# A change to a kernel

A Trainium2 kernel in Tile. Each change is traced through the code before it is run; then its result is given, and at the end why.

## The inputs

From the reference program:

~~~python
D_MODEL = 1024
BATCH = 1
SEQ = 512
DEPTH = 2
N_MIXERS = 4
EXPAND = 2
D_INNER = EXPAND * D_MODEL
EPS = 1e-6
SSD_HEAD_DIM = 64
SSD_HEADS = D_INNER // SSD_HEAD_DIM
SSD_GROUPS = 8
SSD_HPG = SSD_HEADS // SSD_GROUPS
SSD_STATE = 128
SSD_CONV = 5
SSD_CHUNK = 128
SSD_CONV_DIM = D_INNER + 2 * SSD_GROUPS * SSD_STATE
SSD_PROJ = D_INNER + SSD_CONV_DIM + 2 * SSD_HEADS
GLA_HEADS = 4
GLA_DK = D_MODEL // 2 // GLA_HEADS
GLA_DV = D_INNER // GLA_HEADS
GLA_RANK = 16
GLA_NORMALIZER = 16.0
GLA_CHUNK = 64
GLA_QK = GLA_HEADS * GLA_DK
GLA_PROJ = 2 * GLA_QK + 2 * D_INNER + 2 * GLA_RANK
HY_ORDER = 2
HY_SHORT = 3
HY_EMB = 33
HY_BANDS = (HY_EMB - 1) // 2
HY_FFN = 64
HY_INNER = 2
HY_FAST_PCT = 0.3
HY_SLOW_PCT = 1.5
HY_TARGET = 1e-2
HY_PROJ = (HY_ORDER + 2) * D_INNER
HY_FILT = 2 * HY_ORDER * D_INNER
ML_HEADS = 4
ML_DH = D_INNER // ML_HEADS
ML_DK = ML_DH // 2
ML_CONV = 5
ML_CHUNK = 64
ML_PROJ = 3 * D_INNER + 4 * ML_HEADS
DEPTH_2 = 1
CONV_CH = D_MODEL // 2
def setup_inputs(seed=0):
    out = dict(first_inputs(seed))
    for name, value in second_inputs(seed + 1).items():
        if name != "x":
            out[name + "_2"] = value
    return out
def setup_inputs(seed=0):
    import zlib
    import numpy as np
    out = dict(_drawn_inputs(seed))
    spreads = {}
    factors = {'ssd_d': 5.594,
     'ssd_gnorm': 3.005,
     'gla_norm': 3.199,
     'gla_b_gate': 8.0,
     'gla_onorm': 6.421,
     'norm_mix_g_2': 6.617,
     'conv_b_2': 4.364,
     'conv_ln_g_2': 7.59,
     'conv_ln_b_2': 8.0,
     'q_norm_g_2': 8.0,
     'kv_norm_g_2': 8.0,
     'norm_xattn_g_2': 8.0,
     'norm_mem_g_2': 8.0,
     'norm_mlp_g_2': 10.12,
     'final_norm_g_2': 7.969}
    for name, (base, spread) in spreads.items():
        noise = np.random.default_rng([zlib.crc32(name.encode()), seed]).standard_normal(out[name].shape)
        drawn = base * np.exp(spread * noise) if base else spread * noise
        out[name] = jnp.asarray(drawn.astype(out[name].dtype))
    for name, factor in factors.items():
        out[name] = (out[name] * factor).astype(out[name].dtype)
    return out
~~~

## The kernel

This version passes the check below. Parts that the changes do not touch are left out, as marked.

~~~python
import math
import numpy as np
from contextlib import ExitStack, contextmanager
import concourse.bass as bass
import concourse.tile as tile
from concourse import mybir
from concourse.masks import make_identity
from concourse._compat import with_exitstack
F32 = mybir.dt.float32
F32R = mybir.dt.float32r
I32 = mybir.dt.int32
U32 = mybir.dt.uint32
AF = mybir.ActivationFunctionType
ALU = mybir.AluOpType
PSUM = bass.MemoryType.PSUM
DRAM = bass.MemoryType.DRAM
P = 128
S = 512
NT = 4
D = 1024
KD = 8
EPS = 1e-6
BIG = 1.0e30
EARLY = 60
WSP = 4
PMM = 3
class Cols:
    def __init__(self, kb, items):
        self.kb = kb
        self.at = {}
        rows = 0
        for name, ap, n in items:
            self.at[name] = rows
            rows += n
        nt = (rows + P - 1) // P
        self.cols = kb.const.tile([P, nt * P], F32, name="cols")
        self.todo = [[] for _ in range(nt)]
        for name, ap, n in items:
            r = self.at[name]
            d = 0
            while d < n:
                t, o = divmod(r + d, P)
                m = min(n - d, P - o)
                self.todo[t].append((o, m, ap[d : d + m]))
                d += m
    def load(self, tiles=None):
        nc, kb = self.kb.nc, self.kb
        for t, parts in enumerate(self.todo):
            if tiles is not None and t not in tiles:
                continue
            raw = kb.act.tile([P, P], F32, tag="colraw", name="colraw", bufs=2)
            used = max(o + m for o, m, _ in parts)
            for o, m, ap in parts:
                nc.scalar.dma_start(raw[o : o + m], ap)
            ps = kb.psc.tile([P, P], F32, tag="sc", name="colps")
            nc.tensor.transpose(ps[:, :used], raw[:used], kb.ident[:used, :used])
            nc.scalar.copy(self.cols[:, t * P : t * P + used], ps[:, :used])
    def __call__(self, name, i=0):
        c = self.at[name] + i
        return self.cols[:, c : c + 1]
class KB:
    def __init__(self, ctx, tc, I, out):
        self.tc, self.nc, self.I, self.out = tc, tc.nc, I, out
        nc = self.nc
        pool = lambda name, bufs, **k: ctx.enter_context(tc.tile_pool(name=name, bufs=bufs, **k))
        self.const = pool("const", 1)
        self.wraw = pool("wraw", 2)
        self.wsp = pool("wsp", WSP)
        self.act = pool("act", 1)
        self.pmm = pool("pmm", PMM, space=PSUM)
        self.psc = pool("psc", 8 - PMM, space=PSUM)
        self.dram = pool("dram", 1, space=DRAM)
        self.ident = self.const.tile([P, P], F32, name="ident")
        make_identity(nc, self.ident)
        self.ones = self.const.tile([P, P], F32, name="ones")
        nc.gpsimd.memset(self.ones, 1.0)
        self.mhalf = self.const.tile([P, 8], F32, name="mhalf")
        nc.gpsimd.memset(self.mhalf, -0.5)
        self.hT = self.const.tile([P, KD, S], F32, name="hT")
        self.uh = self.const.tile([P, KD, S], F32R, name="uh")
        self.ul = self.const.tile([P, KD, S], F32R, name="ul")
    def chunk_mask(self, pool):
        nc = self.nc
        m = pool.tile([P, S], F32, name="chmask")
        nc.gpsimd.memset(m, 1.0)
        nc.gpsimd.memset(m.rearrange("p (c l) -> p c l", l=P)[:, :, 0:1], 0.0)
        return m
    def early(self):
        return self.tc.high_priority(offset=EARLY)
    @contextmanager
    def later(self, n):
        self.tc.cur_priority += n
        yield
        self.tc.cur_priority -= n
    def load_w(self, src, k):
        raw = self.wraw.tile([P, 2048], F32, tag="w", name="wraw")
        n = src.shape[1]
        v = raw[:, : k * n].rearrange("p (k n) -> p k n", n=n)
        with self.early():
            self.nc.sync.dma_start(v, src.rearrange("(k p) n -> p k n", p=P))
        return v
    def split(self, v):
        nc = self.nc
        k, n = v.shape[1], v.shape[2]
        hi = self.wsp.tile([P, 1024], F32R, tag="wh", name="whi")[:, : k * n].rearrange("p (k n) -> p k n", n=n)
        lo = self.wsp.tile([P, 1024], F32R, tag="wl", name="wlo")[:, : k * n].rearrange("p (k n) -> p k n", n=n)
        with self.early():
            nc.scalar.copy(hi, v)
            nc.vector.tensor_tensor(out=lo, in0=v, in1=hi.bitcast(F32), op=ALU.subtract)
        return hi, lo
    def mm3(self, out, ah, al, bh, bl, start, stop):
        nc = self.nc
        nc.tensor.matmul(out, lhsT=ah, rhs=bh, start=start, stop=False)
        nc.tensor.matmul(out, lhsT=ah, rhs=bl, start=False, stop=False)
        nc.tensor.matmul(out, lhsT=al, rhs=bh, start=False, stop=stop)
    def chan(self, W, c0, m, emit, xh=None, xl=None, k=KD):
# ... lines 117 to 120 left out
        for i0 in range(0, m, per):
# ... lines 122 to 124 left out
            for j0 in range(0, g, step):
                gg = min(step, g - j0)
                hi, lo = self.split(raw[:, :, j0 * P : (j0 + gg) * P])
                for j in range(gg):
                    ps = self.pmm.tile([P, S], F32, tag="mm", name="mmps")
# ... lines 130 to 133 left out
    def tok(self, W, c0, emit, xh=None, xl=None, k=KD, width=256):
# ... lines 135 to 142 left out
        for t in range(nt):
            ps = self.pmm.tile([P, S], F32, tag="mm", name="mmps")
# ... lines 145 to 149 left out
    def hilo(self, hi, lo, src, scale):
        nc = self.nc
        nc.scalar.activation(hi, src, AF.Copy, scale=scale) if not isinstance(scale, float) or scale != 1.0 else nc.scalar.copy(hi, src)
        if isinstance(scale, float) and scale == 1.0:
            nc.vector.tensor_tensor(out=lo, in0=src, in1=hi.bitcast(F32), op=ALU.subtract)
        else:
            nc.vector.scalar_tensor_tensor(out=lo, in0=src, scalar=scale, in1=hi.bitcast(F32),
                                           op0=ALU.mult, op1=ALU.subtract)
    def sums(self, acc):
        nc = self.nc
        n = acc.shape[1] // P
        ps = self.psc.tile([P, NT, 2], F32, tag="sc", name="stps")
        for j in range(n):
            nc.tensor.matmul(ps[:, j, 0:1], lhsT=acc[:, j * P : (j + 1) * P], rhs=self.ones[:, 0:1], start=True, stop=True)
        return ps[:, :n, 0]
    def power(self, dst, src):
        self.nc.gpsimd.tensor_tensor(out=dst, in0=src, in1=self.mhalf[:, : src.shape[1]], op=ALU.pow)
    def rstd_from_sums(self, acc, width, name):
        nc = self.nc
        sm = self.sums(acc)
        n = sm.shape[1]
        ms = self.act.tile([P, n], F32, tag="ms", name="ms", bufs=2)
        nc.vector.tensor_scalar(out=ms, in0=sm, scalar1=1.0 / width, scalar2=EPS, op0=ALU.mult, op1=ALU.add)
        rs = self.const.tile([P, n], F32, name=name)
        self.power(rs, ms)
        return rs
    def row_bcast(self, rs, dst):
        nc = self.nc
        n = rs.shape[1]
        ps = self.psc.tile([P, S], F32, tag="sc", name="rbps")
        for j in range(n):
            nc.tensor.matmul(ps[:, j * P : (j + 1) * P], lhsT=rs[:, j : j + 1].to_broadcast([P, P]), rhs=self.ident,
                             start=True, stop=True)
        nc.scalar.copy(dst, ps[:, : n * P])
    def squares(self, src, acc, first, scale=1.0):
        nc = self.nc
        if first:
            nc.scalar.activation(acc, src, AF.Square, scale=scale)
        else:
            sq = self.act.tile([P, S], F32, tag="sq", name="sq")
            nc.scalar.activation(sq, src, AF.Square, scale=scale)
            nc.vector.tensor_tensor(out=acc, in0=acc, in1=sq, op=ALU.add)
    def norm(self, gname, name):
        acc = self.act.tile([P, S], F32, tag="nacc", name="nacc", bufs=2)
        for k in range(KD):
            self.squares(self.hT[:, k, :], acc, k == 0)
            self.hilo(self.uh[:, k, :], self.ul[:, k, :], self.hT[:, k, :], self.cols(gname, k))
        rs = self.rstd_from_sums(acc, D, name)
        R = self.const.tile([P, S], F32, tag="R", name="R")
        self.row_bcast(rs, R)
        rh = self.const.tile([P, NT], F32, name=name + "h")
        self.nc.vector.tensor_scalar(out=rh, in0=rs, scalar1=0.5, scalar2=None, op0=ALU.mult)
        return rs, rh, R
    def load_x(self, x, gname):
        nc = self.nc
        xr = x.rearrange("(t p) d -> t p d", p=P)
        st = self.const.tile([P, 3, NT], F32, name="xstat")
        xt, xs = [], []
        for t in range(NT):
            a = self.wsp.tile([P, D], F32, tag="wh", name="xt")
            nc.sync.dma_start(a, xr[t])
            xt.append(a)
        for t in range(NT):
            b = self.wsp.tile([P, D], F32, tag="wl", name="xs")
            nc.scalar.activation(b, xt[t], AF.Square, accum_out=st[:, 0, t : t + 1])
            nc.vector.tensor_scalar(out=st[:, 1, t : t + 1], in0=st[:, 0, t : t + 1], scalar1=1.0 / D, scalar2=EPS,
                                    op0=ALU.mult, op1=ALU.add)
            nc.gpsimd.tensor_tensor(out=st[:, 2, t : t + 1], in0=st[:, 1, t : t + 1], in1=self.mhalf[:, 0:1], op=ALU.pow)
            nc.vector.tensor_scalar(out=b, in0=xt[t], scalar1=st[:, 2, t : t + 1], scalar2=None, op0=ALU.mult)
            xs.append(b)
        for k in range(KD):
            ps = self.psc.tile([P, S], F32, tag="sc", name="xps")
            for t in range(NT):
                nc.tensor.transpose(ps[:, t * P : (t + 1) * P], xs[t][:, k * P : (k + 1) * P], self.ident)
            self.hilo(self.uh[:, k, :], self.ul[:, k, :], ps, self.cols(gname, k))
        for k in range(KD):
            ps = self.psc.tile([P, S], F32, tag="sc", name="xps")
            for t in range(NT):
                nc.tensor.transpose(ps[:, t * P : (t + 1) * P], xt[t][:, k * P : (k + 1) * P], self.ident)
            nc.scalar.copy(self.hT[:, k, :], ps)
    def out_proj(self, W, r0, parts):
        nc = self.nc
        ks = [(h, l, i) for h, l in parts for i in range(h.shape[1])]
        k = len(ks)
        per = 2048 // (k * P)
        for i0 in range(0, KD, per):
            raw = self.load_w(W[r0 : r0 + k * P, i0 * P : (i0 + per) * P], k)
            step = 1024 // (k * P)
            for j0 in range(0, per, step):
                hi, lo = self.split(raw[:, :, j0 * P : (j0 + step) * P])
                for j in range(step):
                    m = i0 + j0 + j
                    ps = self.pmm.tile([P, S], F32, tag="mm", name="ops")
                    for kk, (yh, yl, i) in enumerate(ks):
                        self.mm3(ps, hi[:, kk, j * P : (j + 1) * P], lo[:, kk, j * P : (j + 1) * P],
                                 yh[:, i, :], yl[:, i, :], kk == 0, kk == k - 1)
                    nc.vector.tensor_tensor(out=self.hT[:, m, :], in0=ps, in1=self.hT[:, m, :], op=ALU.add)
class SSD:
    G = 8
    def __init__(self, kb):
        self.kb = kb
        self.nc = kb.nc
        I = kb.I
        self.W = I["ssd_w_in"][0]
        self.Wo = I["ssd_w_out"][0]
    def prepare(self, ctx):
        kb, nc = self.kb, self.nc
        pool = lambda name, bufs, **k: ctx.enter_context(kb.tc.tile_pool(name=name, bufs=bufs, **k))
        self.p1 = pool("ssd1", 1)
        self.p2 = pool("ssd2", 2)
        c = self.p1
        self.chmask = kb.chunk_mask(c)
        n = 160 + 32
        self.cw = c.tile([P, n], F32, name="cw")
        a = kb.cols.at["ssd_conv_w"]
        nc.vector.tensor_scalar(out=self.cw, in0=kb.cols.cols[:, a : a + n], scalar1=0.5, scalar2=None, op0=ALU.mult)
    def steps(self):
        kb, nc, I = self.kb, self.nc, self.kb.I
        c = self.p1
        hb = c.tile([64, 2], F32, name="hb")
        nc.scalar.dma_start(hb[:, 0:1], I["ssd_dt_bias"][0].rearrange("d h -> (d h)").unsqueeze(1))
        nc.scalar.dma_start(hb[:, 1:2], I["ssd_a_log"][0].rearrange("d h -> (d h)").unsqueeze(1))
        self.dbc = c.tile([P, 32], F32, name="dbc")
        nc.scalar.dma_start(self.dbc, I["ssd_d"][0].partition_broadcast(P))
        raw = kb.wraw.tile([P, KD, 64], F32, tag="w", name="dtraw")
        nc.sync.dma_start(raw, self.W[:, 6144:6208].rearrange("(k p) n -> p k n", p=P))
        hi, lo = kb.split(raw)
        ps = kb.pmm.tile([64, S], F32, tag="mm", name="dtps")
# ... lines 278 to 280 left out
        t = lambda nm: c.tile([64, S], F32, tag=tg.get(nm, "e0"), name=nm, bufs=1 if nm in tg else 5)
# ... lines 282 to 296 left out
        ea = c.tile([64, 1], F32, name="ea")
# ... lines 298 to 300 left out
        tot = c.tile([64, NT], F32, name="tot")
# ... lines 302 to 306 left out
        self.cumd = kb.dram.tile([64, S], F32, name="cumd")
# ... lines 308 to 313 left out
        et = c.tile([64, NT], F32, name="et")
# ... lines 315 to 319 left out
        for nm, src in (("nlb", tb), ("ec", ta), ("wt", wt)):
            ps = kb.psc.tile([P, NT, 64], F32, tag="sc", name="dtt")
            for j in range(NT):
                nc.tensor.transpose(ps[:, j, :], src[:, j * P : (j + 1) * P], kb.ident[:64, :64])
            o = c.tile([P, NT, 64], F32, name=nm)
# ... lines 325 to 327 left out
        dg = c.tile([64, NT, 64], F32, name="dg")
        nc.vector.tensor_tensor(out=dg, in0=et.unsqueeze(2).to_broadcast([64, NT, 64]),
                                in1=kb.ident[:64, :64].unsqueeze(1).to_broadcast([64, NT, 64]), op=ALU.mult)
        ps = kb.psc.tile([P, NT, 64], F32, tag="sc", name="etps")
        nc.tensor.matmul(ps, lhsT=kb.ones[:64], rhs=dg, start=True, stop=True)
        self.et = c.tile([P, NT, 64], F32, name="etb")
        nc.vector.tensor_copy(self.et, ps)
    def conv(self, ct, ps, acc):
        kb, nc = self.kb, self.nc
        w = lambda j: self.cw[:, j * 32 + ct : j * 32 + ct + 1]
        xp = self.p2.tile([P, S + 4], F32, tag="xp", name="xp")
# ... lines 339 to 347 left out
    def project_xbc(self, g):
        kb, nc = self.kb, self.nc
        outs = {}
        def xbc(key, ct):
            def f(i, ps):
                o = self.p2.tile([P, S], F32, tag=f"xc{key}{i}", name=f"xc{key}", bufs=1 if key == "x" else 2)
                self.conv(ct + i, ps, o)
                outs[key, i] = o
            return f
# ... lines 357 to 360 left out
    def transposes(self, st):
        kb, nc = self.kb, self.nc
        xt = st["xt"] = self.p2.tile([P, NT, 256], F32, tag="xtok", name="xtok")
        bt = st["bt"] = self.p2.tile([P, NT, P], F32, tag="btok", name="btok", bufs=1)
        for src, dst in ((st["B"], bt), (st["x"][0], xt[:, :, 0:P]), (st["x"][1], xt[:, :, P:])):
            ps = kb.psc.tile([P, NT, P], F32, tag="sc", name="xtp")
            for t in range(NT):
                nc.tensor.transpose(ps[:, t, :], src[:, t * P : (t + 1) * P], kb.ident)
            nc.scalar.copy(dst, ps)
    def project_z(self, st):
        kb, nc = self.kb, self.nc
        zs = st["zs"] = self.p2.tile([P, NT, 256], F32, tag="zs", name="zs")
        def z(t, ps):
            th = self.p2.tile([P, 256], F32, tag="zth", name="zth")
            nc.scalar.activation(th, ps, AF.Tanh, scale=0.5)
            nc.vector.scalar_tensor_tensor(out=zs[:, t, :], in0=th, scalar=1.0, in1=ps, op0=ALU.add, op1=ALU.mult)
        kb.tok(self.W, 256 * st["g"], z)
    def decays(self, st):
# ... lines 379 to 381 left out
        for h in range(4):
            es = []
            for d in range(2):
                row = 32 * d + h0 + h
                e = self.p1.tile([P, NT, P], F32, tag=f"e{d}", name="e", bufs=5 if d == 0 else 2)
# ... lines 387 to 395 left out
    def scan_a(self, st):
        kb, nc = self.kb, self.nc
        g, xt, bt, B, C = (st[k] for k in ("g", "xt", "bt", "B", "C"))
        h0 = 4 * g
        h4 = lambda a: a.rearrange("p (h d) -> p h d", d=64)
        cb = kb.psc.tile([P, NT, P], F32, tag="sc", name="cbps")
        for c in range(NT):
            nc.tensor.matmul(cb[:, c, :], lhsT=B[:, c * P : (c + 1) * P], rhs=C[:, c * P : (c + 1) * P], start=True, stop=True)
        cbs = self.p1.tile([P, NT, P], F32, tag="cbs", name="cbs")
        nc.scalar.copy(cbs, cb)
        sa = st["sa"] = self.p1.tile([P, NT, S], F32, tag="sa", name="sa")
        def delta(c, d0, d1):
            xw = self.p2.tile([P, 2, 4, 64], F32, tag="ti", name="xw")
            nd = d1 - d0
            wv = self.wt.rearrange("p c (d h) -> p c d h", d=2)[:, c, d0:d1, h0 : h0 + 4]
            nc.vector.tensor_tensor(out=xw[:, d0:d1], in0=h4(xt[:, c, :]).unsqueeze(1).to_broadcast([P, nd, 4, 64]),
                                    in1=wv.unsqueeze(3).to_broadcast([P, nd, 4, 64]), op=ALU.mult)
            ps = kb.psc.tile([P, 2, 256], F32, tag="sc", name="dsps")
            nc.tensor.matmul(ps[:, d0:d1, :], lhsT=bt[:, c, :], rhs=xw[:, d0:d1], start=True, stop=True)
            return ps
        def carry(dst, src, d, c, ps):
            e = self.et[:, c, 32 * d + h0 : 32 * d + h0 + 4].unsqueeze(2).to_broadcast([P, 4, 64])
            nc.vector.tensor_tensor(out=h4(dst), in0=h4(src), in1=e, op=ALU.mult)
            nc.vector.tensor_tensor(out=dst, in0=ps, in1=dst, op=ALU.add)
        L = lambda c: sa[:, c, 0:256]
# ... lines 421 to 433 left out
    def scan_b(self, st):
        kb, nc = self.kb, self.nc
        g, xt, C, sa, zs, ms = (st[k] for k in ("g", "xt", "C", "sa", "zs", "m"))
        h0 = 4 * g
        h4 = lambda a: a.rearrange("p (h d) -> p h d", d=64)
        ss = self.p2.tile([P, NT], F32, tag="ss", name="ss")
        yg = zs
        for c in range(NT):
            xd = self.p2.tile([P, 256], F32, tag="xd", name="xdsk")
            nc.gpsimd.tensor_tensor(out=h4(xd), in0=h4(xt[:, c, :]),
                                    in1=self.dbc[:, h0 : h0 + 4].unsqueeze(2).to_broadcast([P, 4, 64]), op=ALU.mult)
            d0, d1 = (1 if c == 0 else 0), (1 if c == NT - 1 else 2)
            cs = kb.psc.tile([P, 2, 256], F32, tag="sc", name="csps")
            nc.tensor.matmul(cs[:, d0:d1, :], lhsT=C[:, c * P : (c + 1) * P],
                             rhs=sa[:, c, :].rearrange("p (d n) -> p d n", d=2)[:, d0:d1, :], start=True, stop=True)
            ti = self.p2.tile([P, 2, 256], F32, tag="ti", name="ti")
            nd = d1 - d0
            ev = self.ec.rearrange("p c (d h) -> p c d h", d=2)[:, c, d0:d1, h0 : h0 + 4]
            nc.vector.tensor_tensor(out=ti.rearrange("p d (h e) -> p d h e", e=64)[:, d0:d1],
                                    in0=cs.rearrange("p d (h e) -> p d h e", e=64)[:, d0:d1],
                                    in1=ev.unsqueeze(3).to_broadcast([P, nd, 4, 64]), op=ALU.mult)
            for d in range(d0, d1):
                nc.gpsimd.tensor_tensor(out=xd, in0=xd, in1=ti[:, d, :], op=ALU.add)
            yp = kb.psc.tile([P, 256], F32, tag="sc", name="yps")
            for h in range(4):
                nc.tensor.matmul(yp[:, h * 64 : (h + 1) * 64], lhsT=ms[h][:, c, :], rhs=xt[:, c, h * 64 : (h + 1) * 64],
                                 start=True, stop=True)
            y = yg[:, c, :]
            nc.vector.tensor_tensor(out=xd, in0=yp, in1=xd, op=ALU.add)
            nc.vector.scalar_tensor_tensor(out=y, in0=xd, scalar=0.5, in1=zs[:, c, :], op0=ALU.mult, op1=ALU.mult)
            nc.scalar.activation(ti[:, 0, :], y, AF.Square, accum_out=ss[:, c : c + 1])
        rv = self.p2.tile([P, NT], F32, tag="rv", name="rv")
        nc.vector.tensor_scalar(out=rv, in0=ss, scalar1=1.0 / 256, scalar2=EPS, op0=ALU.mult, op1=ALU.add)
        nc.gpsimd.tensor_tensor(out=rv, in0=rv, in1=kb.mhalf[:, :NT], op=ALU.pow)
        for c in range(NT):
            nc.scalar.activation(yg[:, c, :], yg[:, c, :], AF.Copy, scale=rv[:, c : c + 1])
        yh = self.p2.tile([P, 2, S], F32R, tag="yh", name="yh", bufs=3)
        yl = self.p2.tile([P, 2, S], F32R, tag="yl", name="yl", bufs=3)
        for i in range(2):
            ps = kb.psc.tile([P, S], F32, tag="sc", name="ytp")
            for c in range(NT):
                nc.tensor.transpose(ps[:, c * P : (c + 1) * P], yg[:, c, i * P : (i + 1) * P], kb.ident)
            kb.hilo(yh[:, i, :], yl[:, i, :], ps, kb.cols("ssd_gnorm", 2 * g + i))
        return yh, yl
    def run(self):
        kb = self.kb
        with ExitStack() as ctx:
            self.prepare(ctx)
            done = []
# ... lines 483 to 495 left out
class GLA:
    def __init__(self, kb):
        self.kb = kb
        self.nc = kb.nc
        self.W = kb.I["gla_w_in"][0]
        self.Wo = kb.I["gla_w_out"][0]
    def prepare(self, ctx):
        kb, nc, I = self.kb, self.nc, self.kb.I
        pool = lambda name, bufs, **k: ctx.enter_context(kb.tc.tile_pool(name=name, bufs=bufs, **k))
        self.p1 = pool("gla1", 1)
        self.p2 = pool("gla2", 2)
        c = self.p1
        self.chmask = kb.chunk_mask(c)
        self.wg = c.tile([32, 2, S], F32, name="wg")
# ... lines 510 to 512 left out
        self.w2 = c.tile([P, P], F32, name="w2")
        nc.vector.tensor_scalar(out=self.w2, in0=kb.ident, scalar1=1.0, scalar2=None, op0=ALU.add)
        self.low = c.tile([P, NT, P], F32, name="low")
# ... lines 516 to 519 left out
        raw = kb.wraw.tile([P, KD, 32], F32, tag="w", name="glraw")
        nc.sync.dma_start(raw, self.W[:, 5120:5152].rearrange("(k p) n -> p k n", p=P))
        hi, lo = kb.split(raw)
        ps = kb.pmm.tile([32, S], F32, tag="mm", name="glps")
        for k in range(KD):
            kb.mm3(ps, hi[:, k, :], lo[:, k, :], kb.uh[:, k, :], kb.ul[:, k, :], k == 0, k == KD - 1)
        self.gl = c.tile([32, S], F32, name="gl")
        nc.vector.tensor_tensor(out=self.gl, in0=ps, in1=self.R[:32], op=ALU.mult)
    def gates(self, h):
# ... lines 529 to 531 left out
        for d in range(2):
            b = kb.cols("gla_b_gate", 4 * d + h)
            ps = kb.psc.tile([P, S], F32, tag="sc", name="lgps")
            nc.tensor.matmul(ps, lhsT=self.wg[:, d, h * P : (h + 1) * P], rhs=self.gl, start=True, stop=True)
            e = self.p1.tile([P, S], F32, tag="lge", name="lge", bufs=1)
# ... lines 537 to 539 left out
            lg = self.p1.tile([P, S], F32, tag="lg", name="lg", bufs=1)
            nc.vector.tensor_scalar(out=lg, in0=ps, scalar1=b, scalar2=0.0, op0=ALU.add, op1=ALU.min)
            nc.vector.tensor_tensor(out=lg, in0=lg, in1=e, op=ALU.subtract)
            cm = self.p1.tile([P, S], F32, tag=f"cm{d}", name="cm")
            nc.vector.tensor_tensor_scan(out=cm, data0=self.chmask, data1=lg, initial=0.0, op0=ALU.mult, op1=ALU.add)
            sm = self.p2.tile([P, 3, NT], F32, tag=f"sm{d}", name="sm")
# ... lines 546 to 559 left out
    def project(self, h):
        kb, nc = self.kb, self.nc
        q = self.p1.tile([P, S], F32, tag="q", name="q")
        k = self.p1.tile([P, S], F32, tag="k", name="k")
        def ev(dst, sc):
            return lambda i, ps: nc.vector.scalar_tensor_tensor(out=dst, in0=ps, scalar=sc, in1=self.R, op0=ALU.mult, op1=ALU.mult)
# ... lines 566 to 569 left out
        for d in range(2):
            for src, sc, dst, nm in ((q, 1.0 / 16, qg, "qg"), (k, -1.0 / 16, kg, "kg")):
                t = self.p1.tile([P, S], F32, tag=f"{nm}{d}", name=nm)
# ... lines 573 to 576 left out
        for d in range(2):
            ps = kb.psc.tile([P, NT, P], F32, tag="sc", name="ktp")
# ... lines 579 to 581 left out
            t = self.p1.tile([P, NT, P], F32, tag=f"kt{d}", name="kt")
            nc.scalar.copy(t[:, cs[0] : cs[-1] + 1, :], ps[:, cs[0] : cs[-1] + 1, :])
            kt.append(t)
        v = self.p2.tile([P, NT, S], F32, tag="v", name="v")
        for j in range(2):
            def vf(t, ps, j=j):
                nc.scalar.activation(v[:, t, 256 * j : 256 * (j + 1)], ps, AF.Copy, scale=self.rs[:, t : t + 1])
            kb.tok(self.W, 1024 + 512 * h + 256 * j, vf)
        return dict(h=h, qg=qg, kg=kg, kt=kt, v=v, ws=ws)
    def project_z(self, st):
        kb, nc = self.kb, self.nc
        h = st["h"]
        zs = self.p1.tile([P, NT, S], F32, tag="zs", name="zs")
        for j in range(2):
            def zf(t, ps, j=j):
                th = self.p2.tile([P, 256], F32, tag="zth", name="zth")
                nc.scalar.activation(th, ps, AF.Tanh, scale=self.rh[:, t : t + 1])
                nc.vector.scalar_tensor_tensor(out=zs[:, t, 256 * j : 256 * (j + 1)], in0=th, scalar=1.0, in1=ps,
                                               op0=ALU.add, op1=ALU.mult)
            kb.tok(self.W, 3072 + 512 * h + 256 * j, zf)
        st["zs"] = zs
    def scan_a(self, st):
# ... lines 604 to 606 left out
        for d in range(2):
            ps = kb.psc.tile([P, NT, P], F32, tag="sc", name="atp")
# ... lines 609 to 612 left out
        att = self.p1.tile([P, NT, P], F32, tag="att", name="att")
        nc.vector.tensor_tensor(out=att, in0=aps[0], in1=self.w2.unsqueeze(1).to_broadcast([P, NT, P]), op=ALU.mult)
        nc.vector.copy_predicated(out=att, mask=self.low.bitcast(U32), data=aps[1])
        T = [{}, {}]
        for i in range(3):
            for d in range(2):
                c, n = (i, i + 1) if d == 0 else (3 - i, 2 - i)
                ps = kb.psc.tile([P, S], F32, tag="sc", name="dsp")
                nc.tensor.matmul(ps, lhsT=kt[d][:, c, :], rhs=v[:, c, :], start=True, stop=True)
                t = self.p1.tile([P, S], F32, tag=f"T{d}{n}", name="T")
# ... lines 623 to 630 left out
    def scan_b(self, st):
        kb, nc = self.kb, self.nc
        qg, v, zs, att, T = (st[n] for n in ("qg", "v", "zs", "att", "T"))
        yg = self.p1.tile([P, NT, S], F32, tag="yg", name="yg")
        for c in range(NT):
            cs = slice(c * P, (c + 1) * P)
            ps = kb.psc.tile([P, S], F32, tag="sc", name="op")
            ms = [(att[:, c, :], v[:, c, :])]
            ms += [(qg[d][:, cs], T[d][c]) for d in range(2) if c in T[d]]
            for i, (a, b) in enumerate(ms):
                nc.tensor.matmul(ps, lhsT=a, rhs=b, start=i == 0, stop=i == len(ms) - 1)
            ss = self.p2.tile([P, 2], F32, tag="ss", name="ss")
            sq = self.p1.tile([P, S], F32, tag="lge", name="sqo", bufs=1)
            nc.scalar.activation(sq, ps, AF.Square, accum_out=ss[:, 0:1])
            nc.vector.tensor_scalar(out=ss[:, 0:1], in0=ss[:, 0:1], scalar1=1.0 / 512, scalar2=EPS, op0=ALU.mult, op1=ALU.add)
            nc.gpsimd.tensor_tensor(out=ss[:, 1:2], in0=ss[:, 0:1], in1=kb.mhalf[:, 0:1], op=ALU.pow)
            nc.vector.tensor_tensor(out=ss[:, 0:1], in0=ss[:, 1:2], in1=self.rh[:, c : c + 1], op=ALU.mult)
            nc.vector.scalar_tensor_tensor(out=yg[:, c, :], in0=ps, scalar=ss[:, 0:1], in1=zs[:, c, :],
                                           op0=ALU.mult, op1=ALU.mult)
        outs = []
        for i2 in range(2):
            yh = self.p2.tile([P, 2, S], F32R, tag="yh", name="yh", bufs=2)
            yl = self.p2.tile([P, 2, S], F32R, tag="yl", name="yl", bufs=2)
            for i in range(2):
                ps = kb.psc.tile([P, S], F32, tag="sc", name="ytp")
                j = 2 * i2 + i
                for c in range(NT):
                    nc.tensor.transpose(ps[:, c * P : (c + 1) * P], yg[:, c, j * P : (j + 1) * P], kb.ident)
                kb.hilo(yh[:, i, :], yl[:, i, :], ps, kb.cols("gla_onorm", j))
            outs.append((yh, yl))
        return outs
    def run(self):
        kb = self.kb
        with ExitStack() as ctx:
            self.prepare(ctx)
            parts = None
            for h in range(4):
                st = self.project(h)
                self.scan_a(st)
                self.project_z(st)
                if parts is not None:
                    kb.out_proj(self.Wo, (h - 1) * 512, parts)
                parts = self.scan_b(st)
            kb.out_proj(self.Wo, 3 * 512, parts)
NEG = -3.0e38
NG1 = 6
def rope_tables(kb):
    nc, I = kb.nc, kb.I
    with kb.tc.tile_pool(name="rope", bufs=1) as pool:
        half = 16
        inv = np.power(np.float32(10000.0), -(np.arange(half, dtype=np.float32) / np.float32(half))).astype(np.float32)
        shp = [P, NT, half]
        pos = pool.tile([P, NT], I32, name="pos")
        nc.scalar.dma_start(pos, I["positions_2"][0].rearrange("(t p) -> p t", p=P))
        pf = pool.tile([P, NT], F32, name="posf")
        nc.vector.tensor_copy(pf, pos)
        T = lambda nm: pool.tile(shp, F32, name=nm)
        fr, ang, n, nh, nl, r, t = T("rfr"), T("rang"), T("rn"), T("rnh"), T("rnl"), T("rr"), T("rt")
        for j in range(half):
            nc.gpsimd.memset(fr[:, :, j : j + 1], float(inv[j]))
        nc.vector.tensor_tensor(out=ang, in0=fr, in1=pf.unsqueeze(2).to_broadcast(shp), op=ALU.mult)
        magic = 12582912.0
        nc.vector.tensor_scalar(out=n, in0=ang, scalar1=float(np.float32(1 / (2 * math.pi))), scalar2=magic, op0=ALU.mult, op1=ALU.add)
        nc.vector.tensor_scalar(out=n, in0=n, scalar1=-magic, scalar2=None, op0=ALU.add)
        nc.vector.tensor_scalar(out=nh, in0=n, scalar1=magic * 4096, scalar2=None, op0=ALU.add)
        nc.vector.tensor_scalar(out=nh, in0=nh, scalar1=-magic * 4096, scalar2=None, op0=ALU.add)
        nc.vector.tensor_tensor(out=nl, in0=n, in1=nh, op=ALU.subtract)
        rest = 2 * math.pi
        parts = []
        for e in (9, 20, 31):
            q = math.floor(rest * 2.0 ** e) / 2.0 ** e
            parts.append(q)
            rest -= q
        parts.append(rest)
        nc.vector.tensor_copy(r, ang)
        for q in parts:
            for m in (nh, nl):
                nc.vector.tensor_scalar(out=t, in0=m, scalar1=float(np.float32(-q)), scalar2=None, op0=ALU.mult)
                nc.vector.tensor_tensor(out=r, in0=r, in1=t, op=ALU.add)
        lim = float(np.nextafter(np.float32(math.pi), np.float32(0)))
        kb.sin = kb.const.tile(shp, F32, name="rsin")
        kb.cos = kb.const.tile(shp, F32, name="rcos")
        nc.vector.tensor_scalar(out=t, in0=r, scalar1=lim, scalar2=-lim, op0=ALU.min, op1=ALU.max)
        nc.scalar.activation(kb.sin, t, AF.Sin)
        nc.vector.tensor_scalar(out=nl, in0=t, scalar1=-1.0, scalar2=None, op0=ALU.mult)
        nc.vector.tensor_tensor(out=t, in0=t, in1=nl, op=ALU.max)
        nc.vector.tensor_scalar(out=t, in0=t, scalar1=-1.0, scalar2=math.pi / 2, op0=ALU.mult, op1=ALU.add)
        nc.scalar.activation(kb.cos, t, AF.Sin)
class Block:
    def __init__(self, kb):
        self.kb = kb
        self.nc = kb.nc
        self.W = kb.I["w_in_2"][0]
    def prepare(self, ctx):
        kb, nc, I = self.kb, self.nc, self.kb.I
        pool = lambda name, bufs, **k: ctx.enter_context(kb.tc.tile_pool(name=name, bufs=bufs, **k))
        self.pool = pool
        self.p1 = pool("blkP", 1)
        self.cb = self.p1.tile([P, P], F32, name="cbias")
        nc.gpsimd.memset(self.cb, 0.0)
        nc.gpsimd.affine_select(out=self.cb, in_=self.cb, pattern=[[-1, P]], compare_op=ALU.is_ge, fill=NEG,
                                base=0, channel_multiplier=1)
    def enter(self):
        kb, nc = self.kb, self.nc
        acc = [kb.act.tile([P, S], F32, tag="nacc", name="nacc", bufs=2) for _ in range(2)]
# ... lines 736 to 740 left out
        st = kb.const.tile([P, 4, NT], F32, name="enst")
# ... lines 742 to 749 left out
        self.R = kb.const.tile([P, S], F32, tag="R", name="R")
        kb.row_bcast(r2, self.R)
        R1 = kb.act.tile([P, S], F32, tag="nacc", name="R1", bufs=2)
        kb.row_bcast(r1, R1)
        with kb.later(400):
            for k in range(KD):
                nc.vector.scalar_tensor_tensor(out=kb.hT[:, k, :], in0=kb.hT[:, k, :], scalar=kb.cols("final_norm", k),
                                               in1=R1, op0=ALU.mult, op1=ALU.mult)
    def memory(self):
        kb, nc, I = self.kb, self.nc, self.kb.I
        ss = self.pb.tile([P, 4], F32, name="mss")
        mh = self.pb.tile([P, KD, 256], F32R, tag="cl", name="mh")
        ml = self.pb.tile([P, KD, 256], F32R, tag="ch", name="ml")
        mt = []
        for t in range(2):
            m = kb.wraw.tile([P, D], F32, tag="w", name="memt")
            nc.sync.dma_start(m, I["mem_2"][0, t * P : (t + 1) * P, :])
            sq = self.pb.tile([P, D], F32, tag="msq", name="msq")
# ... lines 768 to 773 left out
        for k in range(KD):
            ps = kb.psc.tile([P, 256], F32, tag="sc", name="mtp")
# ... lines 776 to 778 left out
        self.xk = self.pb.tile([P, 4, 256], F32, name="xk")
        self.xv = self.pb.tile([P, 2, S], F32, name="xv")
        W = I["w_xkv_2"][0]
# ... lines 782 to 785 left out
    def conv_in(self, j):
        kb, nc, W = self.kb, self.nc, self.W
        z = self.p1.tile([P, 30 + S], F32, tag="zp", name="zp", bufs=2)
        def fa(i, ps):
            nc.gpsimd.memset(z[:, 0:30], 0.0)
            nc.vector.tensor_tensor(out=z[:, 30:], in0=ps, in1=self.R, op=ALU.mult)
        def fg(i, ps):
            g = self.p1.tile([P, S], F32, tag="cg", name="cg", bufs=2)
            nc.vector.tensor_tensor(out=g, in0=ps, in1=self.R, op=ALU.mult)
            nc.scalar.activation(g, g, AF.Tanh, scale=0.5)
            nc.vector.scalar_tensor_tensor(out=z[:, 30:], in0=g, scalar=1.0, in1=z[:, 30:], op0=ALU.add, op1=ALU.mult)
            self.conv_tile(j, z)
        kb.chan(W, 128 * j, 1, fa)
        kb.chan(W, 512 + 128 * j, 1, fg)
    def project(self):
        kb, nc, I, W = self.kb, self.nc, self.kb.I, self.W
        self.cq = self.pa.tile([P, 3, S], F32, tag="kt", name="cq")
        self.ckv = self.pa.tile([P, 2, S], F32, tag="T0", name="ckv")
        def lat(dst):
            return lambda i, ps: nc.vector.tensor_tensor(out=dst[:, i, :], in0=ps, in1=self.R, op=ALU.mult)
        kb.chan(W, 1024, 3, lat(self.cq))
        kb.chan(W, 1408, 2, lat(self.ckv))
        raw = kb.wraw.tile([P, KD, 32], F32, tag="w", name="krraw")
        nc.sync.dma_start(raw, W[:, 1664:1696].rearrange("(k p) n -> p k n", p=P))
        hi, lo = kb.split(raw)
        ps = kb.pmm.tile([32, S], F32, tag="mm", name="krps")
        for k in range(KD):
            kb.mm3(ps, hi[:, k, :], lo[:, k, :], kb.uh[:, k, :], kb.ul[:, k, :], k == 0, k == KD - 1)
        self.kr = self.pa.tile([32, S], F32, tag="PT", name="kr", bufs=2)
        nc.vector.tensor_tensor(out=self.kr, in0=ps, in1=self.R[:32], op=ALU.mult)
    def gates(self, i0, n):
        kb, nc = self.kb, self.nc
        def f(i, ps):
            if i0 + i < NG1:
                g = self.p1.tile([P, S], F32, tag="gt", name="gt", bufs=NG1)
            else:
                g = self.pb.tile([P, S], F32, tag="gt", name="gt", bufs=16 - NG1)
            nc.vector.tensor_tensor(out=g, in0=ps, in1=self.R, op=ALU.mult)
            nc.scalar.activation(g, g, AF.Tanh, scale=0.5)
            self.gt[i0 + i] = g
        kb.chan(self.W, 1696 + P * i0, n, f)
    def conv_tile(self, j, z):
        kb, nc = self.kb, self.nc
        if j == 0:
            a = kb.cols.at["conv_w_2"]
            self.cw = self.p1.tile([P, 124], F32, name="cw2")
            nc.vector.tensor_scalar(out=self.cw, in0=kb.cols.cols[:, a : a + 124], scalar1=0.5, scalar2=None, op0=ALU.mult)
            self.ca = self.p1.tile([P, 4, S], F32, tag="bigA", name="cacc")
# ... lines 834 to 836 left out
        for i in range(30):
          with kb.later(1500):
            nc.vector.scalar_tensor_tensor(out=acc, in0=z[:, i : i + S], scalar=w(i), in1=acc, op0=ALU.mult, op1=ALU.add)
    def conv_norm(self):
        kb, nc = self.kb, self.nc
        sm = self.p1.tile([P, S], F32, tag="zp", name="csum", bufs=2)
# ... lines 843 to 845 left out
        ps = kb.psc.tile([P, S], F32, tag="sc", name="cmps")
        nc.tensor.matmul(ps, lhsT=kb.ones, rhs=sm, start=True, stop=True)
        acc = kb.act.tile([P, S], F32, tag="nacc", name="nacc", bufs=2)
# ... lines 849 to 853 left out
        R = self.p1.tile([P, S], F32, tag="cg", name="Rln", bufs=2)
        kb.row_bcast(rs, R)
        gb = self.p1.tile([P, 8], F32, name="lngb")
# ... lines 857 to 859 left out
        self.ch = self.pb.tile([P, 4, S], F32R, tag="ch", name="ch")
        self.cl = self.pb.tile([P, 4, S], F32R, tag="cl", name="cl")
        for j in range(4):
            c = self.ca[:, j, :]
            nc.vector.tensor_tensor(out=c, in0=c, in1=R, op=ALU.mult)
            th = self.p1.tile([P, S], F32, tag="zp", name="lnth", bufs=2)
# ... lines 866 to 869 left out
    def latents(self):
        kb, nc, I = self.kb, self.nc, self.kb.I
        def prep(src, n, gname, name):
            acc = kb.act.tile([P, S], F32, tag="nacc", name="nacc", bufs=2)
            h = self.p1.tile([P, 3, S], F32R, tag="oh", name="lath")
            l = self.p1.tile([P, 3, S], F32R, tag="ol", name="latl")
            for i in range(n):
                kb.squares(src[:, i, :], acc, i == 0)
                kb.hilo(h[:, i, :], l[:, i, :], src[:, i, :], kb.cols(gname, i))
            return h, l, kb.rstd_from_sums(acc, 128 * n, name)
        self.qt = self.pa.tile([P, NT, 8, 96], F32, tag="qt", name="qt")
        h, l, rq = prep(self.cq, 3, "q_norm", "rs_q")
        rqs = self.p1.tile([P, NT], F32, name="rqs")
# ... lines 883 to 885 left out
            def f(t, ps, j=j):
                nc.scalar.activation(qf[:, t, 256 * j : 256 * (j + 1)], ps, AF.Copy, scale=rqs[:, t : t + 1])
            kb.tok(I["w_uq_2"][0], 256 * j, f, xh=h, xl=l, k=3)
        h, l, rk = prep(self.ckv, 2, "kv_norm", "rs_kv")
        self.kt = self.pa.tile([P, NT, 8, 96], F32, tag="kt", name="kt")
        self.vt = self.pa.tile([P, NT, 8, 64], F32, tag="vt", name="vt")
        for j in range(4):
            def f(t, ps, j=j):
                pv = ps.rearrange("p (h d) -> p h d", d=128)
                nc.scalar.activation(self.kt[:, t, 2 * j : 2 * j + 2, 0:64], pv[:, :, 0:64], AF.Copy, scale=rk[:, t : t + 1])
                nc.scalar.activation(self.vt[:, t, 2 * j : 2 * j + 2, :], pv[:, :, 64:128], AF.Copy, scale=rk[:, t : t + 1])
            kb.tok(I["w_ukv_2"][0], 256 * j, f, xh=h, xl=l, k=2)
        ps = kb.psc.tile([P, NT, 32], F32, tag="sc", name="krtp")
        for t in range(NT):
            nc.tensor.transpose(ps[:, t, :], self.kr[:, t * P : (t + 1) * P], kb.ident[:32, :32])
        krt = self.pa.tile([P, NT, 32], F32, name="krt")
        nc.vector.tensor_copy(krt, ps)
        kro = self.pa.tile([P, NT, 32], F32, name="kro")
        tm = self.pa.tile([P, NT, 16], F32, name="krtm")
# ... lines 905 to 917 left out
        w = [self.pa.tile(shp, F32, tag=f"T{i}", name="rw") for i in range(3)]
# ... lines 919 to 925 left out
    def softmax(self, ps, n, dst):
        nc = self.nc
        mx = self.p1.tile([P, 3], F32, tag="smx", name="smx", bufs=4)
        nc.vector.tensor_reduce(out=mx[:, 0:1], in_=ps, axis=mybir.AxisListType.X, op=ALU.max, negate=True)
        nc.scalar.activation(dst, ps, AF.Exp, bias=mx[:, 0:1], accum_out=mx[:, 1:2])
        nc.vector.reciprocal(mx[:, 2:3], mx[:, 1:2])
        nc.vector.tensor_scalar(out=dst, in0=dst, scalar1=mx[:, 2:3], scalar2=None, op0=ALU.mult)
    def attend(self):
        kb, nc = self.kb, self.nc
        self.oh = self.p1.tile([P, 4, S], F32R, tag="oh", name="oh")
        self.ol = self.p1.tile([P, 4, S], F32R, tag="ol", name="ol")
        for hp in range(4):
            op = kb.psc.tile([P, S], F32, tag="sc", name="ops")
            for hh in range(2):
                h = 2 * hp + hh
                T = []
                for src, nm in ((self.qt, "qT"), (self.kt, "kT")):
                    ps = kb.psc.tile([96, S], F32, tag="sc", name="qtp")
                    for t in range(NT):
                        nc.tensor.transpose(ps[:, t * P : (t + 1) * P], src[:, t, h, :], kb.ident)
                    d = self.pa.tile([96, S], F32, tag=f"T{2 * (h % 2) + len(T)}", name=nm)
# ... lines 947 to 949 left out
                for i in range(NT):
                    n = (i + 1) * P
                    ps = kb.psc.tile([P, S], F32, tag="sc", name="scp")
                    nc.tensor.matmul(ps[:, :n], lhsT=T[0][:, i * P : (i + 1) * P], rhs=T[1][:, :n], start=True, stop=True)
                    nc.vector.tensor_tensor(out=ps[:, i * P : n], in0=ps[:, i * P : n], in1=self.cb, op=ALU.add)
                    pb = self.pa.tile([P, n], F32, tag=f"P{i}", name="P")
                    self.softmax(ps[:, :n], n, pb)
                    pbs.append(pb)
                for j in range(NT):
                    ps = kb.psc.tile([P, S], F32, tag="sc", name="ptp")
                    for i in range(j, NT):
                        nc.tensor.transpose(ps[:, i * P : (i + 1) * P], pbs[i][:, j * P : (j + 1) * P], kb.ident)
                    pt = self.pa.tile([P, S], F32, tag="PT", name="PT", bufs=2)
# ... lines 963 to 967 left out
        kb, nc, I = self.kb, self.nc, self.kb.I
        mh, ml = kb.uh, kb.ul
        def fc(i, ps):
            g = self.gt[i]
            nc.vector.scalar_tensor_tensor(out=g, in0=g, scalar=1.0, in1=ps, op0=ALU.add, op1=ALU.mult)
        def fm(i, ps):
            g = self.gt[8 + i]
            nc.vector.scalar_tensor_tensor(out=g, in0=g, scalar=1.0, in1=ps, op0=ALU.add, op1=ALU.mult)
            nc.gpsimd.tensor_tensor(out=g, in0=g, in1=self.gt[i], op=ALU.add)
            kb.hilo(mh[:, i, :], ml[:, i, :], g, 0.5)
# ... lines 978 to 980 left out
    def cross(self):
        kb, nc, I = self.kb, self.nc, self.kb.I
        _, _, R = kb.norm("norm_xattn", "rs_x")
        xq = self.pb.tile([P, 4, S], F32, tag="ch", name="xq")
        kb.chan(I["w_xq_2"][0], 0, 4, lambda i, ps: nc.vector.scalar_tensor_tensor(
            out=xq[:, i, :], in0=ps, scalar=128.0 ** -0.5, in1=R, op0=ALU.mult, op1=ALU.mult))
        oh = self.p1.tile([P, 4, S], F32R, tag="oh", name="xoh")
        ol = self.p1.tile([P, 4, S], F32R, tag="ol", name="xol")
        for h in range(4):
            pt = [kb.psc.tile([P, S], F32, tag="sc", name="xptp") for _ in range(2)]
            for i in range(NT):
                ps = kb.psc.tile([P, 256], F32, tag="sc", name="xsp")
                nc.tensor.matmul(ps, lhsT=xq[:, h, i * P : (i + 1) * P], rhs=self.xk[:, h, :], start=True, stop=True)
                pb = self.pb.tile([P, 256], F32, tag="xP", name="xP", bufs=2)
# ... lines 995 to 997 left out
            op = kb.pmm.tile([P, S], F32, tag="mm", name="xop")
            for j in range(2):
                ptS = self.pb.tile([P, S], F32, tag="gt", name="xPT", bufs=16 - NG1)
# ... lines 1001 to 1004 left out
    def mlp(self):
        kb, nc, I = self.kb, self.nc, self.kb.I
        rs, _, _ = kb.norm("norm_mlp", "rs_m")
        r2 = self.pc.tile([P, NT], F32, name="r2")
        nc.vector.tensor_tensor(out=r2, in0=rs, in1=rs, op=ALU.mult)
        ht = self.pc.tile([P, NT, D], F32, name="ht")
        fg = self.pc.tile([P, D], F32, name="fg")
        nc.scalar.dma_start(fg, I["final_norm_g_2"].partition_broadcast(P))
        for t in range(NT):
            for q in range(2):
                ps = kb.psc.tile([P, S], F32, tag="sc", name="htp")
# ... lines 1016 to 1019 left out
        def up(q):
            fh = self.pc.tile([P, KD, S], F32R, tag="fh", name="ffh", bufs=2)
            fl = self.pc.tile([P, KD, S], F32R, tag="fl", name="ffl", bufs=2)
            def f(i, ps):
                r = self.pc.tile([P, S], F32, tag="rl", name="rl", bufs=2)
                nc.scalar.activation(r, ps, AF.Relu)
                nc.vector.tensor_tensor(out=r, in0=r, in1=r, op=ALU.mult)
                kb.hilo(fh[:, i, :], fl[:, i, :], r, 1.0)
            kb.chan(W1, 1024 * q, KD, f)
            return fh, fl
        def down(q, ff):
            for n in range(4):
                def f(t, ps, n=n):
                    o = ht[:, t, 256 * n : 256 * (n + 1)]
                    nc.vector.scalar_tensor_tensor(out=o, in0=ps, scalar=r2[:, t : t + 1], in1=o, op0=ALU.mult, op1=ALU.add)
                    if q == 3 and n == 3:
                        self.finish(t, ht, fg)
                kb.tok(W2[1024 * q : 1024 * (q + 1), :], 256 * n, f, xh=ff[0], xl=ff[1])
# ... lines 1038 to 1044 left out
    def finish(self, t, ht, fg):
        kb, nc = self.kb, self.nc
        ss = self.pc.tile([P, 2], F32, tag="fss", name="fss", bufs=2)
        sq = self.pc.tile([P, D], F32, tag="rl", name="fsq", bufs=2)
        nc.scalar.activation(sq, ht[:, t, :], AF.Square, accum_out=ss[:, 0:1])
        nc.vector.tensor_scalar(out=ss[:, 0:1], in0=ss[:, 0:1], scalar1=1.0 / D, scalar2=EPS, op0=ALU.mult, op1=ALU.add)
        nc.gpsimd.tensor_tensor(out=ss[:, 1:2], in0=ss[:, 0:1], in1=kb.mhalf[:, 0:1], op=ALU.pow)
        nc.vector.scalar_tensor_tensor(out=ht[:, t, :], in0=ht[:, t, :], scalar=ss[:, 1:2], in1=fg, op0=ALU.mult, op1=ALU.mult)
        nc.sync.dma_start(kb.out[t * P : (t + 1) * P, :], ht[:, t, :])
    def run(self):
        kb = self.kb
        with ExitStack() as ctx:
            self.prepare(ctx)
            self.gt = {}
            with ExitStack() as cx:
                self.pa = cx.enter_context(kb.tc.tile_pool(name="blkA", bufs=1))
# ... lines 1061 to 1067 left out
                self.conv_in(3)
                self.gates(0, NG1)
            self.pb = ctx.enter_context(kb.tc.tile_pool(name="blkB", bufs=1))
            self.gates(NG1, 16 - NG1)
            self.memory()
            self.conv_norm()
            self.merge()
            self.cross()
        with ExitStack() as ctx:
            self.pc = ctx.enter_context(kb.tc.tile_pool(name="blkC", bufs=1))
            self.mlp()
def rows(ap):
    return ap.rearrange("(t p) -> t p", p=P)
@with_exitstack
def kernel_body(ctx: ExitStack, tc: tile.TileContext, I: dict, out: bass.AP):
# ... lines 1083 to 1108 left out
    kb.gg = kb.const.tile([P, KD], F32, name="gg")
# ... lines 1110 to 1114 left out
_INS = ["x", "ssd_norm", "ssd_w_in", "ssd_conv_w", "ssd_conv_b", "ssd_dt_bias", "ssd_a_log", "ssd_d", "ssd_gnorm",
# ... lines 1116 to 1119 left out
def kernel(**inputs):
    import concourse.bacc as _bacc
    from concourse.bass_utils import run_bass_kernel_spmd as _run
    nc = _bacc.Bacc("TRN2", target_bir_lowering=False, num_devices=1)
    arrays, aps = {}, {}
    for name in _INS:
        a = np.ascontiguousarray(inputs[name])
        arrays[f"in_{name}_dram"] = a
        aps[name] = nc.dram_tensor(f"in_{name}_dram", a.shape, mybir.dt.from_np(a.dtype), kind="ExternalInput").ap()
    out = nc.dram_tensor("out_0_dram", (S, D), F32, kind="ExternalOutput").ap()
    with tile.TileContext(nc, schedule_with_timeline_sim=True) as tc:
        kernel_body(tc, aps, out)
    r = _run(nc, [arrays], core_ids=[0])
    return r.results[0]["out_0_dram"].reshape(1, S, D)
~~~

## The check

Each version is built for the chip and then run in the instruction-level simulator with its race detector on. The run must end, and the outputs must be finite and agree with the reference within bounds. A version can fail by a data race, a semaphore race, a deadlock, NaN or inf, wrong values, a read of memory that it has not written, or a refusal by the build. The simulator fills memory that was never written with NaN and refuses most reads of bytes that still belong to an earlier tile. Tile gives a tile its slot at its first write; tiles of one tag take their slots in the order in which the code first writes them, while other ready work may be reordered; a deadlock over slots is found when the kernel is built. The race detector takes semaphore waits and drains, with what follows from them, as order. Queue order serves between TensorE's matmuls and transposes, except in the row-tile case below; on another engine it does not order a compute instruction's write after an earlier compute instruction's read, whatever the distance. It also counts as data races, when nothing orders them, two engines on one PSUM bank and 32-partition quadrant, reads included; two matmuls from different row tiles of one tiling mode into one bank and quadrant; and two Pool instructions in which different Q7 cores both read or both write the same 16 partitions, the cores being counted from each operand's start partition. A wait on an engine's compute instruction covers its earlier compute instructions. Most reads of SBUF or PSUM bytes last written under another tensor's name are refused, padding included.

## Change 1, to the kernel above

~~~diff
--- before.py
+++ after.py
@@ -22,7 +22,7 @@
 EPS = 1e-6
 BIG = 1.0e30
 EARLY = 60
-WSP = 4
+WSP = 3
 PMM = 3
 class Cols:
     def __init__(self, kb, items):
@@ -673,7 +673,7 @@
                 parts = self.scan_b(st)
             kb.out_proj(self.Wo, 3 * 512, parts)
 NEG = -3.0e38
-NG1 = 6
+NG1 = 10
 def rope_tables(kb):
     nc, I = kb.nc, kb.I
     with kb.tc.tile_pool(name="rope", bufs=1) as pool:
~~~

### Trace

1. The diff, in order.
   - Hunk 1: `WSP = 4` becomes 3. It sets `self.wsp = pool("wsp", WSP)`, so tags "wh" and "wl" each have three slots instead of four. Users are `split` and `load_x`.
   - Hunk 2: `NG1 = 6` becomes 10. In `gates`, tag "gt" has `bufs=NG1` in `blkP` and `bufs=16 - NG1` in `blkB`. The "xPT" tile of `cross` shares the second tag. The calls `self.gates(0, NG1)` and `self.gates(NG1, 16 - NG1)` change with it.

2. Space for the pair. A "wh" or "wl" slot is 1024 fp32, 4 KiB per partition, so `wsp` drops from 2 × 4 × 4 = 32 KiB to 24 KiB. A "gt" tile is 512 fp32, 2 KiB, so `blkP` grows by 4 × 2 = 8 KiB and `blkB` shrinks by 8 KiB. While `blkA` is open the net change is 8192 − 8192 = 0 bytes. With `blkB` open it is −8 KiB, and outside the block it is also −8 KiB. No pool that fitted before lacks room because of this.

3. Does NG1 = 10 break indices? `gates(0, 10)` writes `self.gt[0]` to `self.gt[9]`, each from `self.p1` since `i0 + i < NG1`: ten tiles on ten slots. `gates(10, 6)` gives `i0 + i` = 10..15, each from `self.pb`: six tiles on six slots. The weight columns start at `1696 + P * i0` = 2976 for the second call, continuing after ten blocks of 128. `merge` reads `self.gt[i]` and `self.gt[8 + i]`, keys 0..15, all present. Both counts are even. The body of `chan` is partly left out, but it steps through `m` and caps with `min(step, g - j0)`. This closes on the dictionary keys.

4. "xPT" in `cross`: eight tiles (four heads, two each) now go through six slots after six gate tiles. Their first waits are on the gate tiles' last readers, in `merge`, which runs earlier in `run`. Each xPT is consumed within its own head, as far as printed. `gt[8]` and `gt[9]` now live in `blkP`, open until after `cross`. No cycle shows here.

5. `split` with three slots: each call takes one "wh" and one "wl". In `out_proj` the pair feeds matmuls that end before later pairs are needed. Three pairs only shorten the lookahead, and in `kb.split(raw)` for dtraw one pair is consumed at once. `tok` is partly left out, so how many pairs it holds at once is not settled here.

6. `load_x`, the other user. The first loop runs `a = self.wsp.tile([P, D], F32, tag="wh", name="xt")` and `nc.sync.dma_start(a, xr[t])` for t = 0..3. Trip 0 takes slot 0, trip 1 slot 1, trip 2 slot 2. Trip 3 finds none free: xt[3] needs xt[0], xt[1] or xt[2] to be released.
   When is xt[0] released? Its readers are the Square, the `tensor_scalar` into xs[0], and the transposes `xt[t][:, k * P : (k + 1) * P]` of the last loop for k = 0..7. Release needs k = 7. The same holds for xt[1] and xt[2].

7. Could PE run the k = 0..7 transposes of xt[0] without xt[3], by reordering? Each k takes `ps = self.psc.tile([P, S], F32, tag="sc", name="xps")`, and `psc` has 8 − 3 = 5 slots. The ps of k = 0 is released only after `nc.scalar.copy(self.hT[:, k, :], ps)`, which reads all four column blocks, the t = 3 block included, which comes from xt[3]. So at most five k can be open. k = 5 needs one of them closed, which needs xt[3], which needs k = 7. The cycle closes on every order.

8. The second tag has the same shape. `b = self.wsp.tile([P, D], F32, tag="wl", name="xs")` is written for four t, and all four are read up to k = 7 of the first transpose loop. xs[3] waits for xs[0], whose k = 5 transpose waits for an "sc" slot holding k = 0, whose `hilo` reads the xs[3] block. Moreover these ps tiles precede the second loop's under tag "sc" and need xt[3] through xs[3]. With four slots both loops fit exactly, matching the old `WSP = 4` and `NT = 4`.

9. The call of `load_x` is in the omitted part of `kernel_body`. The method is the only printed writer that fills `hT` from `x`, and later phases add to `hT`.

10. Weighing: the NG1 change closes on its indices and balanced bytes. The WSP change leaves four simultaneously live tiles on three slots, in both tags, with no schedule that frees one. No wrong read can occur, since the fourth tile never gets its slot. Slot deadlocks are found at build, so the forecast is a deadlock in `load_x`.

Verdict before the run: it deadlocks (chance of passing: 3 in 100).

### Result

The version deadlocked.

~~~text
DeadlockException: Deadlock detected!
Tile xp_450 (needed by I-451, InstMemset from kernel.py::339) is waiting for a slot of tag 'xp' (without tag= or offset=, a tile's tag is its name) of pool 'ssd2' (bufs=2); all of that tag's slots are held by xp_364, xp_407.
Tile xt_101 (needed by I-102, InstDMACopy from kernel.py::210) is waiting for a slot of tag 'wh' of pool 'wsp' (bufs=3); all of that tag's slots are held by xt_95, xt_97, xt_99.
Tile wraw_418 (needed by I-419, InstDMACopy from kernel.py::100) is waiting for a slot of tag 'w' of pool 'wraw' (bufs=2); all of that tag's slots are held by wraw_332, wraw_375.
Tile xps_158 (needed by I-159, InstMatmult from kernel.py::223) is waiting for a slot of tag 'sc' of pool 'psc' (bufs=5); all of that tag's slots are held by xps_123, xps_130, xps_137, xps_144, xps_151.
Tile colraw_252 (needed by I-253, InstDMACopy from kernel.py::54) is waiting for a slot of tag 'colraw' (without tag= or offset=, a tile's tag is its name) of pool 'act' (bufs=2); all of that tag's slots are held by colraw_227, colraw_240.
If the tiles on a line above must be live at the same time, raise bufs= for their tag or give some of them another tag.
  line 1130, in kernel: with tile.TileContext(nc, schedule_with_timeline_sim=True) as tc:
~~~

## Trying a fix

Steps 6 to 8 found it: `xt_101` is xt[3], kept out of "wh" by `xt_95`, `xt_97` and `xt_99`; `xps_158` is k = 5, kept out of "sc" by five xps tiles. `WSP = 3` set it off; xs[3] needs a place too.

~~~diff
--- before.py
+++ after.py
@@ -206,10 +206,11 @@
         st = self.const.tile([P, 3, NT], F32, name="xstat")
         xt, xs = [], []
+        last = self.wraw.tile([P, 2 * D], F32, tag="w", name="xlast")
         for t in range(NT):
-            a = self.wsp.tile([P, D], F32, tag="wh", name="xt")
+            a = self.wsp.tile([P, D], F32, tag="wh", name="xt") if t < NT - 1 else last[:, 0:D]
             nc.sync.dma_start(a, xr[t])
             xt.append(a)
         for t in range(NT):
-            b = self.wsp.tile([P, D], F32, tag="wl", name="xs")
+            b = self.wsp.tile([P, D], F32, tag="wl", name="xs") if t < NT - 1 else last[:, D : 2 * D]
             nc.scalar.activation(b, xt[t], AF.Square, accum_out=st[:, 0, t : t + 1])
             nc.vector.tensor_scalar(out=st[:, 1, t : t + 1], in0=st[:, 0, t : t + 1], scalar1=1.0 / D, scalar2=EPS,
~~~

Three x tiles and three scaled tiles fill their three slots, and the fourth of each fills one half of a "w" tile of the same 2048 fp32, so no space is added. Later weights keep one "w" slot until `load_x` ends and nothing in `load_x` waits for them. The halves are disjoint. The remaining risk is a left-out user of `wsp`, above all `tok`, that holds more than three pairs; likely it holds two. Chance of passing: 87 in 100.

The patched version passed the check.

The run confirms that the code builds with `WSP = 3` and `NG1 = 10` together and that the patch cures the fault; the patched version was not run on a chip. It gives up some lookahead: `xlast` keeps one of the two "w" slots until the last transposes of xt[3], so only one is left for weight loads. The forecast's count of two pairs in `tok` was a guess at left-out lines.

## Why change 1 failed

Tiles of one tag that must be live at the same time need as many slots as there are tiles. If the readers that would free the first ones depend on the tile that still waits, no order of the work helps. Here the rule comes from the k loops of `load_x`, whose every `ps` takes a column block from each of the four tiles, while the five "sc" slots cannot hold the eight `ps` tiles of one loop at once. Before the change `WSP = 4`, equal to `NT`, protected both tags.

On a chip. The build stops while the instructions are being ordered, so no program exists and nothing reaches a chip.

The trace in hindsight. The forecast was right, and steps 6 to 8 decided it. Step 7 argues from the second transpose loop; step 8 supplies the needed order, and the xps tile that waits is indeed one of the first loop. The "wl" shortage of step 8 does not appear in the message: `xs[3]` has no ready first write while `xt[3]` is missing.

Step 5 left `tok` open and step 4 rested on printed lines of `cross` only. The patched version keeps three `wsp` slots and `NG1 = 10` and passes, so both doubts are settled there. Step 9 rested on the left-out call of `load_x`; the message shows it is traced.

To carry over. When a pool's `bufs` is lowered, check every user of its tags, not only the main one, for a loop that keeps more tiles live at once than the new slot count, and follow their last readers to see whether any is freed before the next first write.
